# A change to a kernel

A Trainium2 kernel in raw Bass. Each change is traced through the code before it is run; then its result is given, and at the end why.

## The inputs

From the reference program:

~~~python
D_MODEL = 1024
BATCH = 1
SEQ = 256
DEPTH = 2
N_BRANCH = 4
A_HEADS = 4
A_HEAD_DIM = 128
A_WIDTH = A_HEADS * A_HEAD_DIM
IDX_HEADS = 4
IDX_DIM = 64
TOPK_MAX = 256
CB_WIDTH = 512
CB_CONV = 31
CC_WIDTH = 512
CC_CONV = 3
SB_HEADS = 4
SB_HEAD_DIM = 128
SB_WIDTH = SB_HEADS * SB_HEAD_DIM
D_FF = 2816
FFN_CONV = 3
ROPE_THETA = 500000.0
ROT_FRACTION_DIV = 4
BLOCK_Q = 128
NORM_EPS = 1e-6
SPLIT_SIZES = (A_WIDTH, A_WIDTH, A_WIDTH, IDX_HEADS * IDX_DIM, IDX_DIM, IDX_HEADS,
               2 * CB_WIDTH, 3 * CC_WIDTH, 3 * SB_WIDTH, N_BRANCH * D_MODEL)
N_IN = sum(SPLIT_SIZES)
N_A_LAYERS = (DEPTH + 1) // 2
N_B_LAYERS = DEPTH - N_A_LAYERS
HEAD_DIM = 64
N_HEADS = D_MODEL // HEAD_DIM
N_KV = 4
GQA_R = N_HEADS // N_KV
KV_DIM = N_KV * HEAD_DIM
NUM_BUCKETS = 32
MAX_DISTANCE = 2048
CMP_BLOCK = 32
CMP_STRIDE = 16
CMP_HIDDEN = 256
SEL_BLOCK = 64
SEL_TOPN = 8
SEL_Q_CHUNK = 16
FORCE_BONUS = 100.0
WIN = 256
BAND_BLOCK = 128
N_DIL = len(DILATIONS)
RMS_EPS = 1e-6
def setup_inputs(seed=0):
    out = dict(first_inputs(seed))
    for name, value in second_inputs(seed + 1).items():
        if name != "x":
            out[name + "_2"] = value
    return out
def setup_inputs(seed=0):
    import zlib
    import numpy as np
    out = dict(_drawn_inputs(seed))
    spreads = {}
    factors = {'g_qa': 6.286,
     'g_ka': 5.846,
     'cb_ln_b': 4.884,
     'norm_mix_2': 4.397,
     'a_b_gate_2': 5.842,
     'a_pe_k_2': 8.0,
     'a_pe_v_2': 3.044,
     'kv_norm_2': 6.677}
    for name, (base, spread) in spreads.items():
        noise = np.random.default_rng([zlib.crc32(name.encode()), seed]).standard_normal(out[name].shape)
        drawn = base * np.exp(spread * noise) if base else spread * noise
        out[name] = __import__('jax').numpy.asarray(drawn.astype(out[name].dtype))
    for name, factor in factors.items():
        out[name] = (out[name] * factor).astype(out[name].dtype)
    return out
~~~

## The kernel

This version passes the check below. Parts that the changes do not touch are left out, as marked.

~~~python
import math
from contextlib import ExitStack
import numpy as np
import concourse.bass as bass
from concourse import mybir
F32 = mybir.dt.float32
F32R = mybir.dt.float32r
I32 = mybir.dt.int32
ALU = mybir.AluOpType
ACT = mybir.ActivationFunctionType
AX = mybir.AxisListType
P = 128
D = 1024
S = 256
TT = S // P
KT = D // P
DEPTH = 2
HEADS = 4
# ... lines 19 to 28 left out
GROUPS = 4
PER_GROUP = 4
QH = 16
DH = 64
CMP_BLOCK = 32
# ... lines 34 to 36 left out
CMP_HIDDEN = 256
# ... lines 38 to 46 left out
A_Q, A_KC, A_VC, A_KS, A_VS, A_KW, A_VW, A_GL = 0, 1024, 1280, 1536, 1792, 2048, 2304, 2560
UNIT = 2048
RAW_SLOTS, HIGH_SLOTS, LOW_SLOTS = 3, 4, 3
C_ID, C_ONE, C_MEAN, C_TRI, C_SNEG, C_SKEEP, C_CAUS, C_FREQ, C_CMP = (0, 128, 256, 384, 512, 640, 768, 896, 920)
C_QUAD = C_CMP + TT * CMP_N
C_COLS = C_QUAD + PER_GROUP
# ... lines 53 to 60 left out
PARAM_TILES = 3 * DEPTH + 1
# ... lines 62 to 80 left out
    for at, half in ((0, 16), (16, 8)):
# ... lines 82 to 99 left out
def spread(ap, dim, n):
    dims = [list(x) for x in ap.ap]
    return bass.AP(ap.tensor, ap.offset, dims[:dim] + [[0, n]] + dims[dim:])
PAR, HEAD_GAIN, IDX_GAIN, GATE_BIAS = (n * P for n in (0, PARAM_TILES, PARAM_TILES + 2 * DEPTH, PARAM_TILES + 2 * DEPTH + 1))
PARAM_COLS = GATE_BIAS + 3 * QH
def packed_parameters(a):
    rows = np.zeros((PARAM_TILES * P, P), np.float32)
# ... lines 107 to 111 left out
        for at, name in ((M_GATE, "b_gate"), (M_MIX, "g_mix"), (M_FFN, "g_ffn"), (M_CB, "cb_conv_b"),
                         (M_LNG, "cb_ln_g"), (M_LNB, "cb_ln_b"), (M_CC, "cc_conv_w")):
            put(R_MISC(l) + at, a[name][l])
        put(R_FFC(l), a["ffn_conv_w"][l])
    for at, name in ((M2_MIX, "norm_mix_2"), (M2_FFN, "norm_ffn_2"), (M2_KV, "kv_norm_2"), (M2_PEK, "a_pe_k_2"),
                     (M2_PEV, "a_pe_v_2")):
# ... lines 118 to 132 left out
        self.sem, self.base = sem, 0
    def at(self, k):
        assert self.base + k > 0
        return self.base + k
    def close(self, n):
        self.base += n
class Stream:
    def __init__(self):
        self.units = []
        self.low = []
        self.freed = []
        self.high = 0
        self.after = {}
        self.made = {"P": 0, "V": 0}
def column_units(w, first, last, engines):
    n = -(-(last - first) // S)
    return [(w[:, first + i * S:min(first + (i + 1) * S, last)], engines[i % len(engines)]) for i in range(n)]
# ... lines 150 to 155 left out
def weight_units(a):
    u = []
    for l in range(DEPTH):
# ... lines 159 to 169 left out
        def gates(i, engines):
            return column_units(w, W_GATE + i * D, W_GATE + (i + 1) * D, engines)
# ... lines 172 to 176 left out
        for c in range(FT // 2):
            u += [(a["w_ffn_gate"][l][:, c * S:(c + 1) * S], "VP"[c == 1]), (a["w_ffn_up"][l][:, c * S:(c + 1) * S], "V")]
        u += turned_units(a["w_ffn_down"][l], FT, "V")
    for l in range(2):
        if l == 0:
# ... lines 182 to 190 stand in the diff
                for n in range(len(DILATIONS)):
                    u += column_units(a["kv_w_2"], 2 * S * n + part, 2 * S * n + part + S, "VP"[part == S and n == 2])
# ... lines 193 to 201 left out
def two_part_transformer(nc, a, unit_shapes, weights, params, consts, onehots, out):
    ctx = ExitStack()
    with ctx:
        place = {}
        def sb(name, shape, dt=F32):
            place[name] = -(-nc.sbuf_base // 32) * 32
            return ctx.enter_context(nc.sbuf_tensor(name, shape, dt))
        def signal(name):
            return Signal(ctx.enter_context(nc.semaphore(name)))
        x = sb("x", [P, KT, S])
        PHASE = 512 // 4
        LEAD_ROWS = PHASE - 16
# ... lines 214 to 217 left out
        cst = sb("cst", [P, C_COLS])
# ... lines 219 to 221 left out
        b_gl = par[:, GATE_BIAS:PARAM_COLS]
        rot = sb("rot", [P, 2, TT, 24])
        stat = sb("stat", [P, 160])
# ... lines 225 to 227 left out
        root_row = sb("root_row", [P, S])
        square_sum = sb("square_sum", [P, S])
        first_gain = sb("first_gain", [P, KT])
        psum = ctx.enter_context(nc.psum_tensor("psum", [P, 8, 512], F32))
# ... lines 232 to 235 left out
        other_tiles = over("hT", at_h, 2 * S + LEAD_ROWS, [2, KT - 1, S])
        hT = [[(other_tiles[:, i, k - 1, :] if k else first_tiles[:, i, 0, :]) for k in range(KT)] for i in range(2)]
        def row_tile(v, k):
            return v[k] if isinstance(v, list) else v[:, k, :]
# ... lines 240 to 263 left out
        def bank(b, n=1):
            return psum[:, b:b + n, :].rearrange("p a b -> p (a b)")
# ... lines 266 to 268 left out
        low_made = {"P": ctx.enter_context(nc.semaphore("low_made_pool")),
                    "V": ctx.enter_context(nc.semaphore("low_made_vector"))}
        unit_used = signal("unit_used")
        bank_full = signal("bank_full")
# ... lines 273 to 277 left out
        root_turned = signal("root_turned")
# ... lines 279 to 286 left out
        side_free = signal("side_free")
# ... lines 288 to 295 left out
        operand_ready = signal("operand_ready")
        inner_ready = signal("inner_ready")
        inner_taken = signal("inner_taken")
# ... lines 299 to 305 left out
        keys_copied = signal("keys_copied")
        blocks_ready = signal("blocks_ready")
        hidden_ready = signal("hidden_ready")
# ... lines 309 to 312 left out
        dense_free = [signal(f"dense_free{i}") for i in range(2)]
        norm_input = signal("norm_input")
        rows_high = signal("rows_high")
        rows_low = signal("rows_low")
# ... lines 317 to 351 left out
        stick_context_ready = signal("stick_context_ready")
        branch_added = signal("branch_added")
# ... lines 354 to 359 stand in the diff
        stream.units = [(n, kt, cols, e) for n, (kt, cols, e) in enumerate(unit_shapes)]
        for _, _, _, e in stream.units:
            stream.made[e] += 1
            stream.low.append((low_made[e], stream.made[e]))
# ... lines 364 to 378 left out
        def v_link(ins):
            v_wait(v_done(ins))
# ... lines 381 to 389 left out
        def make_high(act, upto):
            while stream.high < min(upto, len(stream.units)):
                n = stream.high
                act.wait_ge(raw_landed[n % RAW_SLOTS], 16 * (n // RAW_SLOTS + 1))
                if n >= HIGH_SLOTS:
                    act.wait_ge(*stream.freed[n - HIGH_SLOTS])
                act.activation(part(whi, n, HIGH_SLOTS), part(raw, n, RAW_SLOTS), ACT.Copy).then_inc(high_made, 1)
                stream.high += 1
# ... lines 398 to 404 left out
        def make_lows(dve, upto):
            for n in range(vector_next[0], upto):
                if stream.units[n][3] == "V":
                    make_low(dve, n)
            vector_next[0] = max(vector_next[0], upto)
        def take_unit(pe, n):
            pe.wait_ge(*stream.low[n])
            return unit_parts(n)
# ... lines 413 to 415 left out
        def release_unit(event, k):
            stream.freed.append((event.sem, event.at(k)))
        def three_passes(dst, left, right, first, last):
            nc.tensor.matmul(dst, left[0], right[0], start=first, stop=False)
            nc.tensor.matmul(dst, left[0], right[1], start=False, stop=False)
            return nc.tensor.matmul(dst, left[1], right[0], start=False, stop=last)
# ... lines 422 to 493 left out
        raw_T = {}
# ... lines 495 to 497 left out
        root = stat[:, 4:4 + TT]
# ... lines 499 to 520 left out
        def sum_columns(pe, base, held):
            stream.after[held] = (squares_summed.sem, squares_summed.at(1))
            pe.wait_ge(squares_summed.sem, squares_summed.at(1))
            nc.tensor.matmul(bank((base ^ 4) + 3)[:, 0:S], cst[:, C_ONE:C_ONE + P], square_sum[:, :], start=True, stop=True) \
              .then_inc(columns_summed.sem, 1)
# ... lines 526 to 551 left out
        def whole_high(act, dst, base, gain, b, turn=0):
# ... lines 553 to 559 left out
        def whole_low(dve, dst, base, gain, b, turn=0):
            dve.wait_ge(whole_taken.sem, whole_taken.at(4 * turn + b + 1))
            for j in range(2):
                ins = dve.scalar_tensor_tensor(row_tile(dst[1], 2 * b + j), bank(base + b)[:, j * S:(j + 1) * S],
                                               gain(2 * b + j), row_tile(dst[0], 2 * b + j).bitcast(F32),
                                               ALU.mult, ALU.subtract)
            ins.then_inc(whole_split.sem, 1)
        def whole_turned(pe, turn=0):
            pe.wait_ge(whole_split.sem, whole_split.at(4 * turn + 4))
# ... lines 569 to 580 left out
        def first_unit(pe, w, src, tiles, by_columns, between=None):
# ... lines 582 to 662 left out
        def add_columns_product(operand, nk, base, kind, gain):
            n0, chunks = len(stream.freed), turned_chunks(nk)
            count = sum(D // wide for _, _, wide in chunks)
            final_units = D // chunks[-1][2]
            early = count - final_units
            per_unit = 4 // final_units
            @block.tensor
            def _(pe):
                n = 0
                for k0, kt, wide in chunks:
                    last = k0 + kt == nk
                    for at in range(0, D, wide):
                        w = take_unit(pe, n0 + n)
                        for m in range(at // P, (at + wide) // P):
# ... lines 677 to 683 left out
                            if last and m % 2 == 1:
                                mm.then_inc(unit_used.sem, 1)
                        if last:
                            release_unit(unit_used, early + (at + wide) // (2 * P))
                        else:
                            mm.then_inc(unit_used.sem, 1)
                            release_unit(unit_used, n + 1)
                        n += 1
            def ahead(b):
                return min(early + LOW_SLOTS + b // per_unit, count + 2)
# ... lines 694 to 707 stand in the diff
                begin(dve)
                make_lows(dve, n0 + ahead(0))
# ... lines 710 to 719 stand in the diff
            close_stage()
# ... lines 721 to 723 left out
        def add_rows_product(lhsT, nk, base):
            n0, count = len(stream.freed), nk // 2
            @block.tensor
            def _(pe):
                for c in range(count):
                    w = take_unit(pe, n0 + c)
                    await_pair(pe)
                    last = c == count - 1
# ... lines 732 to 768 left out
        def ffn_up_stage(conv, turned, gain, tables=False, final=False, second=False):
# ... lines 770 to 981 left out
        def mixer_stage(l, turned, norm_gain):
            n0, count, rows, RAW = len(stream.freed), 48, raw_T["mixer"], 4
            INDEX = (RAW, RAW + 1)
            OUTS = (32, 33, 38, 39, 44, 45, 46, 47)
# ... lines 986 to 999 left out
                def own_bank(p):
                    if p >= 2:
                        pe.wait_ge(dense_free[p % 2].sem, dense_free[p % 2].at(p // 2))
                    return bank(p % 2)
# ... lines 1004 to 1100 left out
                def context(u):
                    t, heads = UNITS[u]
                    pe.wait_ge(turned_copied.sem, turned_copied.at(u + 1))
                    for e, h in enumerate(heads):
                        for kt in range(t + 1):
                            n = e * (t + 1) + kt
                            mm = nc.tensor.matmul(ctx_bank(h)[:, t * P:(t + 1) * P], va[:, kt, h * P:(h + 1) * P],
                                                  probs_T[:, u, n * P:(n + 1) * P], start=(kt == 0), stop=(kt == t))
                    mm.then_inc(context_ready.sem, 1)
# ... lines 1110 to 1365 left out
                def lows(n):
                    make_lows(dve, n0 + n)
# ... lines 1368 to 1634 left out
        blkT = [[over(f"{name}_blocks{j}", at_work, (15456, 11360)[j] + 2048 * i, [CMP_BLOCK // 2, P]) for j in range(2)]
                for i, name in enumerate(("key", "value"))]
        fT, fT_pairs = lead_tiles("hidden", at_work, 16, FT)
        def compressed_attention_layer(turned_at, gain):
            table = region(0, QH, S)
            q2 = region(4096, KT, S)
            kd = region(6144, 2, GROUPS, S).rearrange("p a g s -> p a g s")
            vv = region(8192, 2, TT, S).rearrange("p a g s -> p a g s")
            gl = region(9216, TT, 3 * QH)
            kcmp = region(9312, 2, GROUPS, S).rearrange("p a g s -> p a g s")
# ... lines 1645 to 1651 left out
            hid = region(22624, 2, CMP_HIDDEN)
            hid2 = region(23136, 2, CMP_HIDDEN)
            hidT = region(23648, 2, P)
# ... lines 1655 to 1672 stand in the diff
            def most(s):
# ... lines 1674 to 1684 left out
            def own(p):
                return bank(p % 2)
            @block.tensor
            def _(pe):
                unit = [None]
                def own_bank(p):
                    if p >= 2:
                        pe.wait_ge(dense_free[p % 2].sem, dense_free[p % 2].at(p // 2))
# ... lines 1693 to 1752 stand in the diff
                    for k in range(2):
                        mm = nc.tensor.transpose(b[:, k * P:(k + 1) * P], hid[:, i, k * P:(k + 1) * P], ident)
                    mm.then_inc(bank_full.sem, 1)
                def key_out():
                    pe.wait_ge(table_load.sem, table_load.at(16 * (P // ROWS + 2)))
                    pe.wait_ge(hidden_copied.sem, hidden_copied.at(1))
                    b = own_bank(KEY_OUT)
                    for lo in (0, DH):
                        for k in range(2):
                            mm = nc.tensor.matmul(b[lo:lo + DH, 0:P], w2[:, 0, k, :], hidT[:, k, :],
                                                  start=(k == 0), stop=(k == 1))
                    mm.then_inc(bank_full.sem, 1)
# ... lines 1765 to 1772 left out
                def block_scores(t):
# ... lines 1774 to 1785 left out
                def turn_blocks(c):
# ... lines 1787 to 1789 left out
                    for q in range(2):
                        for t in range(TT):
                            rows = cprob[:, t, 4 * (2 * c + q):4 * (2 * c + q) + 4, :].rearrange("p h n -> p (h n)")
                            mm = nc.tensor.transpose(b[:, q * S + t * P:q * S + (t + 1) * P], rows, ident)
                    mm.then_inc(bank_full.sem, 1)
                def block_context(g):
# ... lines 1796 to 1827 left out
                def context(s):
# ... lines 1829 to 1834 left out
                    last = g < 2 and s % 4 == 3
                    for n in range(2 * (t + 1)):
                        st, kt = n // (t + 1), n % (t + 1)
                        for e in range(2):
                            mm = nc.tensor.matmul(b[DH * e:DH * e + DH], vv[:, st, kt, g * DH:(g + 1) * DH],
                                                  turned[:, 2 * (s % 2) + e, n * P:(n + 1) * P],
# ... lines 1841 to 1875 stand in the diff
                begin(act)
                def load_tables(*rows_from):
                    for r in rows_from:
                        src = bass.AP(table_dram.tensor, P - 1 - r, [[SPAN, ROWS], [HEAD_SKEW, QH], [1, S]])
                        act.dma_start(table[r:r + ROWS], src).then_inc(table_load.sem, 16)
                def evict(n):
# ... lines 1882 to 1885 left out
                    if n in Q_UNITS:
                        j = 2 * Q_UNITS.index(n)
                        ins = act.activation(q2[:, j:j + 2, :].rearrange("p a s -> p (a s)"), b, ACT.Copy, scale=DH ** -0.5)
# ... lines 1889 to 1904 stand in the diff
                        act.wait_ge(maxima_ready.sem, maxima_ready.at(2 * s + e + 1))
# ... lines 1906 to 1910 left out
                def copies(s):
                    _, t, _ = step(s)
                    for e in range(2):
                        act.wait_ge(probs_turned.sem, probs_turned.at(2 * s + e + 1))
                        act.activation(turned[:, 2 * (s % 2) + e, 0:2 * (t + 1) * P], bank(6 + e)[:, 0:2 * (t + 1) * P],
# ... lines 1916 to 1922 stand in the diff
                    if i:
                        act.wait_ge(operand_ready.sem, operand_ready.at(i))
                    act.activation(blkT[i][0][:, :, :], blk[i], ACT.Copy).then_inc(inner_ready.sem, 1)
                def tanh(i):
                    act.wait_ge(hidden_ready.sem, hidden_ready.at(2 * i + 1))
                    act.activation(hid2[:, i, :], hid2[:, i, :], ACT.Tanh, scale=math.sqrt(2.0 / math.pi)) \
                       .then_inc(inner_taken.sem, 1)
                def copy_hidden(i):
# ... lines 1931 to 1942 left out
                def copy_keys():
                    act.wait_ge(bank_full.sem, bank_full.at(KEY_OUT + 1))
                    act.activation(kcT, own(KEY_OUT)[:, 0:P], ACT.Copy).then_inc(dense_free[KEY_OUT % 2].sem, 1)
                def block_exps(t):
                    act.wait_ge(block_maxima.sem, block_maxima.at(t + 1))
                    n = (7, CMP_N)[t]
                    act.activation(cprob[:, t, :, 0:n], cprob[:, t, :, 0:n], ACT.Exp).then_inc(block_exped.sem, 1)
                def copy_blocks(c):
                    p = CMP_TURN[c]
                    act.wait_ge(bank_full.sem, bank_full.at(p + 1))
                    act.activation(cprob_T[:, 2 * c:2 * c + 2, :].rearrange("p a s -> p (a s)"), own(p), ACT.Copy) \
                       .then_inc(dense_free[p % 2].sem, 1)
# ... lines 1955 to 2004 stand in the diff
                        src = part[:, c, :]
# ... lines 2006 to 2012 left out
            def _(dve):
# ... lines 2014 to 2019 stand in the diff
                    src = own(p)[DH:P].rearrange("p (j s) -> p j s", j=2)
                    dve.tensor_copy(dst[0:DH, 1:GROUPS:2, :], src)
                    dve.tensor_copy(dst[DH:P, 1:GROUPS:2, 0:S - shift], src[:, :, shift:S]).then_inc(keys_copied.sem, 1)
# ... lines 2023 to 2031 stand in the diff
                    dve.tensor_tensor(bv[:, :, :, 0:CMP_N], src, added, ALU.add).then_inc(blocks_ready.sem, 1)
                def block_low(i):
                    dve.wait_ge(inner_ready.sem, inner_ready.at(i + 1))
# ... lines 2035 to 2041 stand in the diff
                    dve.wait_ge(dense_free[p % 2].sem, dense_free[p % 2].at(p // 2 + 1))
                    v_link(dve.tensor_tensor(z, y, y, ALU.mult))
                    v_link(dve.tensor_scalar(z, z, 0.044715, 1.0, ALU.mult, ALU.add))
                    dve.tensor_tensor(z, z, y, ALU.mult).then_inc(hidden_ready.sem, 1)
                def gelu_out(i):
                    y, z = hid[:, i, :], hid2[:, i, :]
                    dve.wait_ge(inner_taken.sem, inner_taken.at(i + 1))
                    v_link(dve.tensor_scalar(z, z, 1.0, 0.5, ALU.add, ALU.mult))
                    dve.tensor_tensor(y, y, z, ALU.mult).then_inc(hidden_ready.sem, 1)
                def value_rows():
                    dve.wait_ge(bank_full.sem, bank_full.at(VALUE_OUT + 1))
# ... lines 2053 to 2056 left out
                def block_logits():
                    for t in range(TT):
                        n = (7, CMP_N)[t]
                        for e in range(2):
# ... lines 2061 to 2063 left out
                            first = CMP_BLOCK - 1 + (1 - t) * P
# ... lines 2065 to 2069 left out
                    for t in range(TT):
# ... lines 2071 to 2074 left out
                        dve.tensor_tensor(pr, pr, spread(mx, 2, n), ALU.subtract).then_inc(block_maxima.sem, 1)
                def block_weights(t):
# ... lines 2077 to 2084 left out
                    v_link(dve.reciprocal(mx, mx))
                    v_link(dve.tensor_tensor(mx, mx, gl[:, t, 0:3 * QH:3], ALU.mult))
# ... lines 2087 to 2109 stand in the diff
                    j, t, keys = step(s)
                    for e in range(2):
# ... lines 2112 to 2129 left out
                def sum_group(g):
# ... lines 2131 to 2133 left out
                    dve.tensor_tensor(part[:, g, :], own(p), part[:, g, :], ALU.add).then_inc(group_summed.sem, 1)
                maxima(0)
                for s in range(STEPS):
# ... lines 2137 to 2181 stand in the diff
                for c in range(GROUPS):
                    dve.wait_ge(context_read.sem, context_read.at(c + 1))
                    src = (part[:, c, :] if c < 2 else bank(4 + c % 2)).rearrange("p (a s) -> p a s", a=2)
                    dve.tensor_tensor(joined_pairs[1][c], src, joined_pairs[0][c].bitcast(F32), ALU.subtract).then_inc(parts_ready.sem, 1)
                end(dve)
            bank_full.close(products)
            dense_free[0].close(CMP_TURN[1] // 2 + 1)
# ... lines 2189 to 2195 stand in the diff
                event.close(total)
            hand_over(4)
            root_turned.close(1)
            close_turn()
            close_stage()
        ND = len(DILATIONS)
# ... lines 2202 to 2207 left out
        def dilated_attention_layer(turned, gain_kv, gain_q):
            n0, KV, QUADS, STEPS = len(stream.freed), 2 * ND, 4, QH
            count = KV + QUADS * ND
            LEAD = KV + ND
            rows = raw_T["dilated"]
# ... lines 2213 to 2221 left out
            FILL = {}
# ... lines 2223 to 2241 left out
            def own(n):
                return bank(4 + n % 2) if n < LEAD else bank(4)
# ... lines 2244 to 2318 left out
                def fill(s, which):
                    if s in FILL and FILL[s][which]:
                        dense_half(*FILL[s][which])
# ... lines 2322 to 2573 left out
    units = weight_units(inputs)
# ... lines 2575 to 2589 left out
~~~

## The check

Each version is built for the chip and then run in the instruction-level simulator with its race detector on. The run must end, and the outputs must be finite and agree with the reference within bounds. A version can fail by a data race, a semaphore race, a deadlock, NaN or inf, wrong values, a read of memory that it has not written, or a refusal by the build. The simulator fills memory that was never written with NaN and refuses most reads of bytes that still belong to an earlier tile. The race detector takes semaphore waits and drains, with what follows from them, as order. Queue order serves between TensorE's matmuls and transposes, except in the row-tile case below; on another engine it does not order a compute instruction's write after an earlier compute instruction's read, whatever the distance. It also counts as data races, when nothing orders them, two engines on one PSUM bank and 32-partition quadrant, reads included; two matmuls from different row tiles of one tiling mode into one bank and quadrant; and two Pool instructions in which different Q7 cores both read or both write the same 16 partitions, the cores being counted from each operand's start partition. A wait on an engine's compute instruction covers its earlier compute instructions. Most reads of SBUF or PSUM bytes last written under another tensor's name are refused, padding included.

## Change 1, to the kernel above

~~~diff
--- before.py
+++ after.py
@@ -182,9 +182,14 @@
             w = a["a_w_in_2"][0]
             def hidden(name):
                 return [(a[name][0][i * 1024:(i + 1) * 1024, :], "V") for i in range(2)]
-            for first in (A_GL, A_VS, A_VW, A_KS, A_KW, A_Q, A_KC, A_VC, A_Q + S, A_Q + 2 * S):
-                u += column_units(w, first, min(first + S, A_GL + 3 * QH), "VP"[first == A_VW])
-            u += hidden("a_w1_k_2") + hidden("a_w1_v_2") + column_units(w, A_Q + 3 * S, A_Q + 4 * S, "V")
+            both = np.concatenate([w[:, A_VS:A_VS + S], w[:, A_GL:A_GL + 3 * QH]], axis=1)
+            u += [(both[i * 512:(i + 1) * 512], "V") for i in range(2)]
+            for first in (A_VW, A_KC, A_VC, A_KS, A_KW, A_Q, A_Q + S):
+                u += column_units(w, first, first + S, "VP"[first in (A_VW, A_VC)])
+            u += hidden("a_w1_k_2")
+            for first in (A_Q + 2 * S, A_Q + 3 * S):
+                u += column_units(w, first, first + S, "V")
+            u += hidden("a_w1_v_2")
             u += turned_units(a["a_w_out_2"][0], KT, "V")
         else:
             for part in (S, 0):
@@ -354,6 +359,9 @@
         branch_taken = [signal(f"branch_taken{i}") for i in range(4)]
         branch_ready = [signal(f"branch_ready{i}") for i in range(4)]
         bias_load = [signal(f"bias_load{i}") for i in range(2)]
+        values_full = signal("values_full")
+        values_taken = signal("values_taken")
+        keys_scaled = signal("keys_scaled")
         stored = ctx.enter_context(nc.semaphore("stored"))
         block = ctx.enter_context(nc.Block())
         stream = Stream()
@@ -694,14 +702,16 @@
             @block.scalar
             def _(act):
                 begin(act)
+                act.activation(stat[:, 150:151], cst[:, C_ONE:C_ONE + 1], ACT.Sqrt)
                 make_high(act, n0 + min(early + HIGH_SLOTS, count + 3))
-                act.activation(stat[:, 150:151], cst[:, C_ONE:C_ONE + 1], ACT.Sqrt)
                 for b in range(4):
                     act.wait_ge(rows_added.sem, rows_added.at(b + 1))
                     high_pair(act, raw_T[kind], gain, b)
                     square_pair(act, b)
-                    if b < 3 and (b + 1) % per_unit == 0:
-                        make_high(act, n0 + min(early + HIGH_SLOTS + (b + 1) // per_unit, count + 3))
+                    if b < 3 and per_unit == 1:
+                        make_high(act, n0 + min(early + HIGH_SLOTS + b + 1, count + 3))
+                if per_unit > 1:
+                    make_high(act, n0 + count + 3)
                 end(act)
             @block.vector
             def _(dve):
@@ -710,10 +720,12 @@
                 for b in range(4):
                     dve.wait_ge(unit_used.sem, unit_used.at(early + b + 1))
                     dve.tensor_tensor(pair_of(x, b), pair_of(x, b), bank(base + b), ALU.add).then_inc(rows_added.sem, 1)
-                    if b < 3:
+                    if b < 3 and per_unit == 1:
                         make_lows(dve, n0 + ahead(b + 1))
                     low_pair(dve, raw_T[kind], gain, b)
                     sum_squares(dve, b)
+                if per_unit > 1:
+                    make_lows(dve, n0 + count + 2)
                 end(dve)
             unit_used.close(early + 4)
             rows_added.close(4)
@@ -1655,18 +1667,20 @@
             kcT = region(24160, P)
             vcx = region(24288, GROUPS, PER_GROUP, DH).rearrange("p g e d -> p g e d")
             cprob = region(25312, TT, QH, CMP_PAD)
-            n0, LEAD, STEPS = len(stream.freed), 6, QH
-            Q_UNITS = (5, 8, 9, 14)
-            KEY_UNITS = {3: 0, 4: 1}
-            RAW, rows = 3, raw_T["blocks"]
-            BLOCK_UNITS = {6: 0, 7: 1}
-            HIDDEN_UNITS = (10, 11, 12, 13)
-            product_of = {n: n - (n > 10) - (n > 12) for n in range(15)}
-            TURN_HIDDEN, KEY_OUT, CMP_SCORES, VALUE_OUT, CMP_TURN = (13, 14), 15, (16, 17), 18, (19, 20)
-            GROUP_BLOCKS = (21, 22)
-            products = 23
-            FILL = {0: ((6, 0), (6, 1)), 1: ((7, 0), (7, 1)), 2: ((8, 0), (8, 1)), 3: ((9, 0), None), 4: ((9, 1), None),
-                    5: ((10, 0), None), 6: ((11, 0), None), 7: ((12, 0), None), 8: ((13, 0), None), 9: ((14, 0), (14, 1))}
+            n0, STEPS = len(stream.freed), QH
+            VALUE_UNIT, RAW, LEAD, rows = 2, 4, 8, raw_T["blocks"]
+            BLOCK_UNITS = {3: 0, 4: 1}
+            KEY_UNITS = {5: 0, 6: 1}
+            Q_UNITS = (7, 8, 11, 12)
+            HIDDEN_UNITS = {9: (0, 0), 10: (0, 1), 13: (1, 0), 14: (1, 1)}
+            product_of = {3: 2, 4: 3, 5: 4, 6: 5, 7: 6, 8: 7, 9: 8, 10: 8, 11: 9, 12: 12, 13: 13, 14: 13}
+            HIDDEN_OUT, TURN_HIDDEN, KEY_OUT, CMP_SCORES, VALUE_OUT, CMP_TURN = (8, 13), (10, 16), 11, (14, 15), 17, (18, 19)
+            GROUP_BLOCKS = (20, 21)
+            products = 22
+            LOWS = {0: 10, 1: 11, 2: 12, 5: 13, 6: 14, 7: 15, 8: 16, 10: 17, 14: 18}
+            HIGHS = {0: 12, 2: 13, 3: 14, 4: 15, 7: 16, 8: 17, 9: 18, 10: 19}
+            FILL = {0: (8, 0), 1: (8, 1), 2: (9, 0), 3: (10, 0), 4: (11, 0), 5: (11, 1), 6: (12, 0), 7: (12, 1),
+                    8: (13, 0), 9: (14, 0)}
             def columns(first, s):
                 first += 12 * (s % 2)
                 return stat[:, first:first + 4].rearrange("p (e a) -> p e a", e=2)
@@ -1693,60 +1707,79 @@
                     return own(p)
                 def filled(mm, n):
                     mm.then_inc(bank_full.sem, 1)
+                def gates_and_values():
+                    w = [take_unit(pe, n0 + i) for i in range(2)]
+                    wd = S + 3 * QH
+                    def product(t, k, left, right, first, last):
+                        return nc.tensor.matmul(own(t)[:, 0:wd], rows[left][k][:, t * P:(t + 1) * P],
+                                                w[k // 4][right][:, k % 4, :], start=first, stop=last)
+                    awaited = 0
+                    for q, t in ((0, 0), (1, 0), (0, 1), (1, 1), (2, 0), (2, 1), (3, 0), (3, 1)):
+                        if q == awaited:
+                            pe.wait_ge(rows_high.sem, rows_high.at(q + 1))
+                            awaited += 1
+                        for k in (2 * q, 2 * q + 1):
+                            product(t, k, 0, 0, k == 0, False)
+                            product(t, k, 0, 1, False, False)
+                    pe.wait_ge(rows_low.sem, rows_low.at(1))
+                    for t in range(TT):
+                        if t:
+                            sum_columns(pe, turned_at, n0 + VALUE_UNIT)
+                        for k in range(KT):
+                            mm = product(t, k, 1, 0, False, k == KT - 1)
+                        mm.then_inc(bank_full.sem, 1)
+                    for i in range(2):
+                        release_unit(bank_full, 2)
+                def window_values():
+                    w = take_unit(pe, n0 + VALUE_UNIT)
+                    b = bank(2)
+                    for j in range(TT):
+                        for k in range(KT):
+                            mm = three_passes(b[:, j * S:(j + 1) * S], [v[k][:, j * P:(j + 1) * P] for v in rows],
+                                              [v[:, k, :] for v in w], k == 0, k == KT - 1)
+                    mm.then_inc(values_full.sem, 1)
+                    release_unit(values_full, 1)
+                def hidden_part(n):
+                    i, c = HIDDEN_UNITS[n]
+                    p = product_of[n]
+                    w = take_unit(pe, n0 + n)
+                    if c == 0:
+                        pe.wait_ge(operand_ready.sem, operand_ready.at(i + 1))
+                        own_bank(p)
+                    for k in range(8):
+                        m = 8 * c + k
+                        mm = three_passes(own(p)[:, 0:CMP_HIDDEN], [v[:, m, :] for v in blkT[i]], [v[:, k, :] for v in w],
+                                          m == 0, m == CMP_BLOCK // 2 - 1)
+                    if c == 0:
+                        mm.then_inc(unit_used.sem, 1)
+                        release_unit(unit_used, i + 1)
+                    else:
+                        mm.then_inc(bank_full.sem, 1)
+                        release_unit(bank_full, p + 1)
                 def dense_half(n, j):
                     p = product_of[n]
                     if j == 0:
                         unit[0] = take_unit(pe, n0 + n)
-                        if n in HIDDEN_UNITS:
-                            if n % 2 == 0:
-                                pe.wait_ge(operand_ready.sem, operand_ready.at((n - 10) // 2 + 1))
-                                own_bank(p)
-                        else:
-                            own_bank(p)
-                            for m in KEY_UNITS:
-                                if n == m + 2:
-                                    pe.wait_ge(keys_copied.sem, keys_copied.at(KEY_UNITS[m] + 1))
-                            for m in BLOCK_UNITS:
-                                if n == m + 2:
-                                    pe.wait_ge(keys_copied.sem, keys_copied.at(BLOCK_UNITS[m] + 3))
-                    w = unit[0]
-                    b = own(p)
-                    if n in HIDDEN_UNITS:
-                        i, c = (n - 10) // 2, n % 2
-                        for k in range(8):
-                            m = 8 * c + k
-                            mm = three_passes(b[:, 0:CMP_HIDDEN], [v[:, m, :] for v in blkT[i]], [v[:, k, :] for v in w],
-                                              m == 0, m == CMP_BLOCK // 2 - 1)
-                        if c == 0:
-                            mm.then_inc(unit_used.sem, 1)
-                            release_unit(unit_used, i + 1)
-                        else:
-                            mm.then_inc(bank_full.sem, 1)
-                            release_unit(bank_full, p + 1)
-                        return
-                    wd = stream.units[n0 + n][2]
-                    if n == 0:
-                        if j:
-                            tiles = [b[:, e * S:e * S + wd] for e in range(TT)]
-                            first_unit(pe, w, rows, tiles, False, lambda: sum_columns(pe, turned_at, n0 + 2)) \
-                                .then_inc(bank_full.sem, 1)
-                            release_unit(bank_full, 1)
-                        return
-                    if n == RAW and j == 0:
-                        whole_turned(pe)
+                        own_bank(p)
+                        if n in BLOCK_UNITS:
+                            pe.wait_ge(values_taken.sem, values_taken.at(BLOCK_UNITS[n] + 1))
+                        if n - 2 in BLOCK_UNITS or n - 2 in KEY_UNITS:
+                            pe.wait_ge(keys_copied.sem, keys_copied.at(n - 4))
+                        if n == RAW:
+                            whole_turned(pe)
                     for k in range(KT):
-                        if n < RAW:
-                            mm = three_passes(b[:, j * S:j * S + wd], [v[k][:, j * P:(j + 1) * P] for v in rows],
-                                              [v[:, k, 0:wd] for v in w], k == 0, k == KT - 1)
-                        else:
-                            mm = three_passes(b[:, j * S:(j + 1) * S], [v[:, k, j * P:(j + 1) * P] for v in w],
-                                              [row_tile(v, k) for v in hT], k == 0, k == KT - 1)
+                        mm = three_passes(own(p)[:, j * S:(j + 1) * S], [v[:, k, j * P:(j + 1) * P] for v in unit[0]],
+                                          [row_tile(v, k) for v in (rows if n < RAW else hT)], k == 0, k == KT - 1)
                     if j:
                         mm.then_inc(bank_full.sem, 1)
                         release_unit(bank_full, p + 1)
-                def fill(s, which):
-                    if s in FILL and FILL[s][which]:
-                        dense_half(*FILL[s][which])
+                def fill(s):
+                    if s in FILL:
+                        n, j = FILL[s]
+                        if n in HIDDEN_UNITS:
+                            hidden_part(n)
+                        else:
+                            dense_half(n, j)
                 def turn_hidden(i):
                     pe.wait_ge(hidden_ready.sem, hidden_ready.at(2 * i + 2))
                     b = own_bank(TURN_HIDDEN[i])
@@ -1841,35 +1874,37 @@
                                                   start=(s % 4 == 0 and n == 0), stop=last and n == 2 * t + 1)
                     if last:
                         mm.then_inc(group_ready.sem, 1)
-                for n in range(LEAD):
+                gates_and_values()
+                window_values()
+                for n in range(VALUE_UNIT + 1, LEAD):
                     for j in range(2):
                         dense_half(n, j)
+                pe.wait_ge(values_taken.sem, values_taken.at(3))
                 scores(0)
                 for s in range(STEPS):
-                    fill(s, 0)
+                    fill(s)
                     if s + 1 < STEPS:
                         scores(s + 1)
-                    if s == 10:
+                    if s in (10, 11):
+                        block_scores(s - 10)
+                    if s:
+                        context(s - 1)
+                    if s == 5:
+                        turn_hidden(0)
+                    if s == 6:
+                        key_out()
+                    if s == 12:
                         turn_hidden(1)
-                    if s in (11, 12):
-                        block_scores(s - 11)
                     if s == 13:
                         value_out()
-                    if s:
-                        context(s - 1)
+                    if s == 14:
+                        turn_blocks(0)
+                        turn_blocks(1)
                     if s == 15:
-                        turn_blocks(0)
+                        for g in range(3):
+                            block_context(g)
                     turn(s)
-                    fill(s, 1)
-                    if s == 9:
-                        turn_hidden(0)
-                    if s == 10:
-                        key_out()
-                turn_blocks(1)
-                block_context(0)
-                block_context(1)
                 context(STEPS - 1)
-                block_context(2)
                 block_context(3)
             @block.scalar
             def _(act):
@@ -1889,16 +1924,29 @@
                     elif n in KEY_UNITS:
                         for lo in (0, DH):
                             ins = act.activation(kd[lo:lo + DH, KEY_UNITS[n], 0:GROUPS:2, :], halves, ACT.Copy)
-                    elif n in BLOCK_UNITS:
+                    else:
+                        if n < RAW:
+                            act.wait_ge(keys_scaled.sem, keys_scaled.at(1))
                         act.activation(kcmp[0:DH, BLOCK_UNITS[n], 0:GROUPS:2, :], halves, ACT.Copy)
                         ins = act.activation(kcmp[DH:P, BLOCK_UNITS[n], 0:GROUPS:2, 0:S - 1], halves[:, :, 1:S], ACT.Copy)
-                    else:
-                        act.wait_ge(root_turned.sem, root_turned.at(1))
-                        for t in range(TT):
-                            ins = act.activation(vv[:, n - 1, t], b[:, t * S:(t + 1) * S], ACT.Copy, scale=root[:, t:t + 1])
                     ins.then_inc(dense_free[p % 2].sem, 1)
-                    if n != LEAD - 2:
-                        make_high(act, n0 + n + HIGH_SLOTS + 1)
+                def take_values():
+                    act.wait_ge(root_turned.sem, root_turned.at(1))
+                    for t in range(TT):
+                        act.wait_ge(bank_full.sem, bank_full.at(t + 1))
+                        act.activation(vv[:, 0, t], own(t)[:, 0:S], ACT.Copy, scale=root[:, t:t + 1]) \
+                           .then_inc(values_taken.sem, 1)
+                def take_window_values():
+                    act.wait_ge(values_full.sem, values_full.at(1))
+                    for t in range(TT):
+                        ins = act.activation(vv[:, 1, t], bank(2)[:, t * S:(t + 1) * S], ACT.Copy, scale=root[:, t:t + 1])
+                    ins.then_inc(values_taken.sem, 1)
+                def gates():
+                    for t in range(TT):
+                        act.wait_ge(dense_free[t].sem, dense_free[t].at(1))
+                    act.activation(gl.rearrange("p t c -> p (t c)"), gl.rearrange("p t c -> p (t c)"), ACT.Sigmoid) \
+                       .then_inc(side_free.sem, 1)
+                    act.activation(stat[:, 150:151], cst[:, C_ONE:C_ONE + 1], ACT.Exp)
                 def exps(s):
                     _, t, keys = step(s)
                     for e in range(2):
@@ -1916,7 +1964,7 @@
                                        ACT.Copy).then_inc(turned_copied.sem, 1)
                 def take_group(g):
                     act.wait_ge(group_ready.sem, group_ready.at(g + 1))
-                    act.wait_ge(bank_full.sem, bank_full.at(product_of[11] + 1))
+                    act.wait_ge(bank_full.sem, bank_full.at(HIDDEN_OUT[0] + 1))
                     act.activation(part[:, g, :], bank(4 + g), ACT.Copy).then_inc(group_taken.sem, 1)
                 def block_high(i):
                     act.wait_ge(blocks_ready.sem, blocks_ready.at(i + 1))
@@ -1955,50 +2003,53 @@
                 root_of_variance(act, turned_at)
                 act.wait_ge(side_store.sem, side_store.at(0))
                 load_tables(0, ROWS)
-                make_high(act, n0 + HIGH_SLOTS)
+                make_high(act, n0 + 5)
+                take_values()
                 for b in range(4):
                     whole_high(act, hT, turned_at, gain, b)
                 load_tables(2 * ROWS, 3 * ROWS)
-                for n in range(1, LEAD):
-                    evict(n)
-                    if n == 1:
-                        act.wait_ge(dense_free[0].sem, dense_free[0].at(1))
-                        act.activation(gl.rearrange("p t c -> p (t c)"), gl.rearrange("p t c -> p (t c)"), ACT.Sigmoid) \
-                           .then_inc(side_free.sem, 1)
-                        act.activation(stat[:, 150:151], cst[:, C_ONE:C_ONE + 1], ACT.Exp)
+                make_high(act, n0 + 6)
+                evict(3)
+                take_window_values()
+                make_high(act, n0 + 7)
+                block_high(0)
+                evict(4)
+                make_high(act, n0 + 8)
+                gates()
+                block_high(1)
+                evict(5)
+                make_high(act, n0 + 9)
+                evict(6)
+                make_high(act, n0 + 10)
+                evict(7)
+                make_high(act, n0 + 11)
                 for s in range(STEPS):
                     exps(s)
-                    if s == 3:
-                        evict(8)
-                    if s == 11:
-                        copy_keys()
                     if s:
                         copies(s - 1)
-                    if s == 15:
-                        copy_blocks(0)
-                    if s in (8, 9):
-                        tanh(s - 8)
-                        take_group(s - 8)
-                    if s == 1:
-                        evict(6)
-                    if s == 2:
-                        evict(7)
-                    if s == 3:
-                        block_high(0)
+                    if s in (2, 6, 8):
+                        evict({2: 8, 6: 11, 8: 12}[s])
+                    if s == 4:
+                        tanh(0)
                     if s == 5:
-                        evict(9)
-                        block_high(1)
-                    if s in (6, 7, 8, 9):
-                        make_high(act, n0 + s + 4 + HIGH_SLOTS + 1)
+                        copy_hidden(0)
+                    if s == 6:
+                        copy_keys()
+                        take_group(0)
+                    if s == 9:
+                        take_group(1)
                     if s == 10:
-                        evict(14)
-                        copy_hidden(0)
-                        copy_hidden(1)
-                    if s == 13:
+                        tanh(1)
+                    if s == 12:
                         for t in range(TT):
                             block_exps(t)
+                        copy_hidden(1)
+                    if s == 14:
+                        for c in range(2):
+                            copy_blocks(c)
+                    if s in HIGHS:
+                        make_high(act, n0 + HIGHS[s])
                 copies(STEPS - 1)
-                copy_blocks(1)
                 for c in range(GROUPS):
                     if c < 2:
                         act.wait_ge(group_summed.sem, group_summed.at(c + 1))
@@ -2014,6 +2065,12 @@
                 begin(dve)
                 def lows(n):
                     make_lows(dve, n0 + n)
+                def scale_keys():
+                    b = own(product_of[3])
+                    dve.wait_ge(bank_full.sem, bank_full.at(product_of[3] + 1))
+                    dve.tensor_tensor(b.rearrange("p (j s) -> p j s", j=2), b.rearrange("p (j s) -> p j s", j=2),
+                                      spread(root_row[:, :], 1, 2), ALU.mult).then_inc(keys_scaled.sem, 1)
+                    dve.wait_ge(keys_scaled.sem, keys_scaled.at(1))
                 def odd_copy(n, dst, shift):
                     p = product_of[n]
                     dve.wait_ge(bank_full.sem, bank_full.at(p + 1))
@@ -2023,9 +2080,9 @@
                 def make_blocks(i):
                     pe_col = R_PART2 + (M2_PEK, M2_PEV)[i]
                     bv = blk[i].rearrange("p m (g n) -> p m g n", g=GROUPS)
-                    p = product_of[6 + i]
+                    p = product_of[3 + i]
                     dve.wait_ge(dense_free[p % 2].sem, dense_free[p % 2].at(p // 2 + 1))
-                    dve.wait_ge(keys_copied.sem, keys_copied.at(i + 3))
+                    dve.wait_ge(keys_copied.sem, keys_copied.at(i + 1))
                     v = kcmp[:, i]
                     src = bass.AP(v.tensor, v.offset, [list(v.ap[0]), [2, CMP_BLOCK // 2], [S, GROUPS], [CMP_STRIDE, CMP_N]])
                     added = spread(spread(par[:, pe_col:pe_col + CMP_BLOCK // 2], 2, GROUPS), 3, CMP_N)
@@ -2035,7 +2092,7 @@
                     dve.tensor_tensor(blkT[i][1][:, :, :], blk[i], blkT[i][0][:, :, :].bitcast(F32), ALU.subtract) \
                        .then_inc(operand_ready.sem, 1)
                 def gelu_in(i):
-                    p = product_of[11 + 2 * i]
+                    p = HIDDEN_OUT[i]
                     dve.wait_ge(bank_full.sem, bank_full.at(p + 1))
                     y, z = hid[:, i, :], hid2[:, i, :]
                     dve.tensor_copy(y, own(p)[:, 0:CMP_HIDDEN]).then_inc(dense_free[p % 2].sem, 1)
@@ -2087,23 +2144,30 @@
                     dve.tensor_tensor(pr, pr, spread(mx, 2, n), ALU.mult).then_inc(blocks_probs.sem, 1)
                 roots_of_rows(dve, turned_at)
                 root_columns(dve, turned_at)
-                dve.wait_ge(bank_full.sem, bank_full.at(1))
                 for t in range(TT):
-                    ins = dve.scalar_tensor_tensor(gl[:, t], own(0)[:, t * S:t * S + 3 * QH], root[:, t:t + 1], b_gl[:, :],
-                                                   ALU.mult, ALU.add)
-                ins.then_inc(dense_free[0].sem, 1)
+                    dve.wait_ge(bank_full.sem, bank_full.at(t + 1))
+                    dve.scalar_tensor_tensor(gl[:, t], own(t)[:, S:S + 3 * QH], root[:, t:t + 1], b_gl[:, :],
+                                             ALU.mult, ALU.add).then_inc(dense_free[t].sem, 1)
+                lows(4)
                 whole_rows(dve, turned_at)
-                lows(4)
+                for b in range(4):
+                    whole_low(dve, hT, turned_at, gain, b)
                 for i in range(2):
                     ins = dve.memset(blk[i].rearrange("p m (g n) -> p m g n", g=GROUPS)[:, :, :, CMP_N:], 0.0)
                 v_link(ins)
-                for b in range(4):
-                    whole_low(dve, hT, turned_at, gain, b)
+                scale_keys()
+                odd_copy(3, kcmp[:, 0], 1)
                 lows(6)
-                odd_copy(3, kd[:, 0], 0)
+                make_blocks(0)
+                odd_copy(4, kcmp[:, 1], 1)
                 lows(7)
-                odd_copy(4, kd[:, 1], 0)
+                block_low(0)
+                make_blocks(1)
+                odd_copy(5, kd[:, 0], 0)
                 lows(8)
+                block_low(1)
+                odd_copy(6, kd[:, 1], 0)
+                lows(9)
                 dve.wait_ge(side_free.sem, side_free.at(1))
                 dve.wait_ge(table_load.sem, table_load.at(16 * (P // ROWS + 2)))
                 def maxima(s):
@@ -2137,45 +2201,23 @@
                     weigh(s)
                     if s + 1 < STEPS:
                         maxima(s + 1)
-                    if s == 0:
-                        lows(9)
-                    if s == 1:
-                        odd_copy(6, kcmp[:, 0], 1)
-                        make_blocks(0)
-                        lows(10)
-                    if s == 2:
-                        odd_copy(7, kcmp[:, 1], 1)
+                    if s in LOWS:
+                        lows(LOWS[s])
                     if s == 3:
-                        lows(11)
-                        block_low(0)
+                        gelu_in(0)
                     if s == 4:
-                        make_blocks(1)
-                        lows(12)
-                    if s == 5:
-                        lows(13)
-                    if s == 6:
-                        block_low(1)
-                        lows(14)
-                    if s == 7:
-                        gelu_in(0)
-                        lows(15)
-                    if s == 8:
                         gelu_out(0)
+                    if s == 9:
                         gelu_in(1)
-                        lows(16)
-                    if s == 9:
+                        v_link(dve.memset(cprob.rearrange("p t h n -> p (t h n)"), 0.0))
+                    if s == 10:
                         gelu_out(1)
-                        lows(17)
-                    if s == 10:
-                        lows(18)
                     if s == 11:
-                        v_link(dve.memset(cprob.rearrange("p t h n -> p (t h n)"), 0.0))
+                        block_logits()
                     if s == 12:
-                        block_logits()
+                        block_weights(0)
                     if s == 13:
                         value_rows()
-                        block_weights(0)
-                    if s == 14:
                         block_weights(1)
                 for g in range(2):
                     sum_group(g)
@@ -2189,7 +2231,7 @@
             dense_free[1].close(CMP_TURN[1] // 2)
             for event in (scores_ready, maxima_ready, exps_ready, probs_ready, probs_turned, turned_copied):
                 event.close(2 * STEPS)
-            for event, total in ((unit_used, 2), (operand_ready, 2), (inner_ready, 2), (inner_taken, 2), (hidden_ready, 4),
+            for event, total in ((values_full, 1), (values_taken, 3), (keys_scaled, 1), (unit_used, 2), (operand_ready, 2), (inner_ready, 2), (inner_taken, 2), (hidden_ready, 4),
                                  (hidden_copied, 2), (blocks_ready, 2), (keys_copied, 4), (blocks_probs, TT),
                                  (block_maxima, TT), (block_exped, TT), (side_free, 1), (context_ready, 2), (group_ready, 2), (group_taken, 2), (group_summed, 2),
                                  (context_read, GROUPS), (table_load, 16 * (P // ROWS + 2))):
~~~

### Trace

1. The hunks, in order.
- `weight_units`: the new order is 0,1 `both` (512 × 304 each), 2 VW ("P"), 3 KC, 4 VC ("P"), 5 KS, 6 KW, 7,8 Q, 9,10 `a_w1_k_2`, 11,12 Q, 13,14 `a_w1_v_2`.
- New signals `values_full`, `values_taken`, `keys_scaled`.
- `add_columns_product`, ScalarE: Sqrt moved first; for `per_unit > 1`, `make_high(n0 + count + 3)` moved to the end.
- The same on VectorE: `make_lows(n0 + count + 2)` moved to the end.
- Constants: new `product_of`, 22 products, `CMP_TURN = (18, 19)`.
- TensorE: `gates_and_values` (banks 0, 1), `window_values` (bank 2), `hidden_part`, new `dense_half`.
- TensorE schedule reordered, with a `values_taken.at(3)` wait before `scores(0)`.
- ScalarE: `evict` cut down; `take_values`, `take_window_values`, `gates` added.
- `take_group` waits on `HIDDEN_OUT[0] + 1`.
- ScalarE schedule reordered.
- VectorE: `scale_keys` added (in place in bank 0); indices in `make_blocks` and `gelu_in` changed.
- VectorE prologue: gates read from `own(t)[:, S:S + 48]`; step schedule reordered.
- Closes added for the three new signals; the `dense_free` closes keep their formula.

2. Units and shapes. The count is 2 + 7 + 2 + 2 + 2 = 15, matching indices 0 to 14. A unit of `both` has 4 k-tiles × 304 = 1216 values, under `UNIT = 2048`, and `w[k // 4][right][:, k % 4, :]` covers k = 0 to 7. The output `own(t)[:, 0:304]` is 1216 bytes, inside one 2 KiB bank. The lines that form `unit_shapes` are left out.

3. Accumulation in `gates_and_values`. For t = 0 the first product is (q 0, k 0) with `start=True` in bank 0; for t = 1 it is (0, 1), k 0, in bank 1. The groups interleave but lie in different banks, so neither start clears the other's bits. `rows_high` is awaited at 1, 2, 3, 4 on entering q = 0 to 3. `bank_full` reaches 1 after tile 0 and 2 after tile 1, and both units are released at 2. `window_values` puts two groups in bank 2 one after the other: j = 0 is finished before j = 1 starts, so only bits are cleared.

4. Readers of bank 0 after `bank_full` = 1. Values and gate logits now share a bank.
- VectorE: `dve.wait_ge(bank_full.sem, bank_full.at(t + 1))`, then `scalar_tensor_tensor(gl[:, t], own(t)[:, S:S + 3 * QH], ...)`, which reads columns 256 to 303 on all 128 partitions and increments `dense_free[t]`.
- ScalarE: `act.activation(vv[:, 0, t], own(t)[:, 0:S], ACT.Copy, scale=root[:, t:t + 1])`, which reads columns 0 to 255 on the same partitions and increments `values_taken`.

Is one of them ordered behind the other?

5. ScalarE's waits before its read of `own(0)`. `root_of_variance` stands ahead of VectorE's gate reads. `side_store.at(0)` belongs to an earlier stage. `make_high(act, n0 + 5)` makes units 3 and 4 and waits on DMA landings and on `freed[n0 - 1]` and `freed[n0]`; the latter is `bank_full.at(2)`, a TensorE event. `take_values` then waits on `root_turned.at(1)` and `bank_full.at(t + 1)`. The first `dense_free[t].at(1)` wait on ScalarE is in `gates()`, which comes after `evict(4)`, far behind `take_values`. The increment of `root_turned` is in lines left out; in the printed lines VectorE runs `root_columns` before the gate reads, and those reads themselves consume `root`.

6. VectorE's waits before its read. After `roots_of_rows` and `root_columns` there is only the `bank_full` wait. No printed VectorE line waits on `values_taken`; that signal is awaited only by TensorE, in `dense_half` and before `scores(0)`. In the passing version the two engines read different banks here: VectorE read `own(0)`, while ScalarE began at `evict(1)` in bank 1. Now both read bank 0 on all four quadrants, and then bank 1, with no printed wait between them. The Trainium skill, "PSUM — Partial Sum Buffer", states that a ScalarE read against a VectorE read in one bank and quadrant collides even on disjoint columns, and the check counts such a pair as a data race.

7. The overwrite of banks 0 and 1. Unit 3 (p = 2) waits on `dense_free[0].at(1)` and `values_taken.at(1)`; unit 4 (p = 3) waits on `dense_free[1].at(1)` and `values_taken.at(2)`. Both readers are covered before TensorE writes again. Bank 2 is read by `take_window_values` after `values_full.at(1)`, and `scores(0)` is held by `values_taken.at(3)`.

8. `scale_keys`. It has one PSUM tensor input, `root_row` from SBUF, and an fp32 write, all legal on VectorE. `evict(3)` waits on `keys_scaled.at(1)`, and VectorE's own wait orders `odd_copy(3)` after the write. `odd_copy` reads partitions 64 to 127; the definition of `halves` is left out. Units 5 and 6 wait on `keys_copied.at(1)` and `.at(2)`, units 7 and 8 on `.at(3)` and `.at(4)`, matching the four `odd_copy` calls in order.

9. Progress of the prologue.
- `lows(4)` makes the low of unit 3; its high comes from `make_high(n0 + 5)`, gated by `bank_full` = 2, which needs nothing later.
- `whole_low` needs `whole_high`, which follows `take_values` on ScalarE.
- `evict(3)` needs `scale_keys`, which follows `whole_low`.
- `block_high(0)` needs `make_blocks(0)`, which needs `dense_free[0].at(2)` from `evict(3)`, already issued.
- `make_high` up to 6, 7 and 8 waits on the release of units 1, 2 and 3, all issued earlier on TensorE.

No cycle appears ahead of the pair in step 4.

10. Closing counts. `bank_full.close(22)` fits products 0 to 21. `dense_free[0].close(19 // 2 + 1)` is 10, for even products 0 to 18, which is ten. `dense_free[1].close(19 // 2)` is 9. The odd products freed are 1 (gate read), 3, 5, 7, 9 (`evict`), 11 (`copy_keys`), 13 (`gelu_in`), 15, 17 and 19 (`copy_blocks(1)`), ten in all; the increments for 15 and 17 are in lines left out. The passing version had `CMP_TURN[1] = 20`, giving 11 for 0 to 20 and 10 for 1 to 19, exact only because 20 is even. With 19 the base of `dense_free[1]` ends one short.

11. Weighing. The first fault met is the unordered pair of steps 4 to 6: ScalarE's `take_values` and VectorE's gate reads in banks 0 and 1, at the very start of `compressed_attention_layer`. It is a missing order rather than a matter of timing, so it is present on every schedule. The miscounted close of `dense_free[1]` stands at the end of this layer, no later stage waits on `dense_free`, and it ranks second. The run is forecast to stop with a data race on PSUM bank 0.

Verdict before the run: it fails with a data race (chance of passing: 3 in 100).

### Result

The version failed with a data race.

~~~text
PsumBankConflict: PSUM bank conflict (core 0): DVE READ(psum) and the earlier Activation READ(psum) both use PSUM bank 0, partitions 0-31, and nothing orders them: the earlier instruction is Activation instruction #605 and engine DVE is only synchronized with Activation instructions through #600.
Prior Instruction I-13691 : ACT Activation wait:S[bank_full]>=157 out=[dt.float32@work_set+8192:[[26624, 128], [1, 256]]] in=[dt.float32@psum_set:[[4096, 128], [1, 256]], 0, dt.float32@stat_set+4:[[160, 128], [1, 1]], 0] func=ActivationFunctionType.Copy  update:S[values_taken]++1
Current Instruction I-14000 : DVE TensorScalarPtr wait:S[bank_full]>=157 out=[dt.float32@work_set+9216:[[26624, 128], [1, 48]]] in=[dt.float32@psum_set+256:[[4096, 128], [1, 48]], dt.float32@stat_set+4:[[160, 128], [1, 1]], dt.float32@par_set+1536:[[1584, 128], [1, 48]]] op0=AluOpType.mult reverse0=False op1=AluOpType.add reverse1=False apply_transpose=False is_tensor_scalar_addr=False is_scalar_tensor_tensor=True is_tensor_tensor_scan=False negate_second_output=False  update:S[dense_free0]++1
~~~

## Trying a fix

Steps 4 to 6 found this fault: I-13691 is the `take_values` copy and I-14000 the gate read, both in bank 0 after `bank_full` 157, with VectorE synchronized only through Activation #600, not #605. Step 10 found the short `dense_free[1]` close, mended too.

~~~diff
--- before.py
+++ after.py
@@ -2147,4 +2147,5 @@
                 for t in range(TT):
                     dve.wait_ge(bank_full.sem, bank_full.at(t + 1))
+                    dve.wait_ge(values_taken.sem, values_taken.at(t + 1))
                     dve.scalar_tensor_tensor(gl[:, t], own(t)[:, S:S + 3 * QH], root[:, t:t + 1], b_gl[:, :],
                                              ALU.mult, ALU.add).then_inc(dense_free[t].sem, 1)
@@ -2229,5 +2230,5 @@
             bank_full.close(products)
             dense_free[0].close(CMP_TURN[1] // 2 + 1)
-            dense_free[1].close(CMP_TURN[1] // 2)
+            dense_free[1].close((CMP_TURN[1] + 1) // 2)
             for event in (scores_ready, maxima_ready, exps_ready, probs_ready, probs_turned, turned_copied):
                 event.close(2 * STEPS)
~~~

Each gate read now follows the ScalarE copy of its own bank. `take_values` needs only `bank_full`, the roots and highs through unit 4, none of which needs `lows(4)`, so no cycle appears. The close becomes 10, the count of odd products 1 to 19. The remaining risk is a fault hidden behind the first one, such as an overlap of work regions in left-out lines under the earlier block and group work. Chance of passing: 70 in 100.

The patched version passed the check.

The run confirms that nothing in the check objects once each gate read waits for `values_taken` of its own tile; the patched version was not run on a chip. The patch cures the race and keeps the shared banks. The two reads of one bank can no longer overlap, and `lows(4)` now stands behind both copies. "needs only" is incomplete: `side_store.at(0)` also stands ahead of `take_values`. The close, now 10, was not tested alone.

## Why change 1 failed

The deciding rule is in the message and in the Trainium skill, "PSUM — Partial Sum Buffer": two engines on one bank and quadrant collide, read against read too. Before the change ScalarE began in bank 1 and reached bank 0 only with product 2, which `own_bank` held behind `dense_free[0].at(1)`, the gate read's own increment.

On a chip. Overlapping reads would end, by that page, with status 1004 and mostly wrong data (not run).

The trace in hindsight. Steps 4 to 6 decided it. Step 9 slipped: unit 3's high is not "gated by `bank_full` = 2"; it waits on `freed[n0 - 1]`, and unit 4's high carries that wait. Step 5 rested on left-out lines for `root_turned`; the message settles that no hidden wait orders the pair. Step 8 left `halves` open, and step 10 assumed the increments for products 15 and 17. On that assumption step 10's count holds, and the patched version closes `dense_free[1]` with `(CMP_TURN[1] + 1) // 2`, which is 10. The short close was not run alone.

To carry over. When a change packs two results into one PSUM bank, list every engine that reads or writes the bank and, for each two that touch the same 32-partition quadrant, find an order between them; a shared wait on the matmul orders neither reader against the other. When products are renumbered, recount each `close` that is computed from a product number, parity included.
